# Preparing most of the second half's feed-forward operands during attention, with a DRAM spill and reload

A Trainium2 kernel in Tile, reviewed for correctness before it was run.

## The reference

~~~python
import jax, jax.numpy as jnp
from jax import lax
import numpy as np
D_MODEL = 1024
BATCH = 1
SEQ = 2048
DEPTH = 1
N_HEADS_ATTN = 8
HEAD_DIM = 64
ATTN_WIDTH = N_HEADS_ATTN * HEAD_DIM
IDX_HEADS = 8
IDX_DIM = 32
TOPK_MAX = 256
Q_BLOCK = 128
CONV_WIDTH = D_MODEL - ATTN_WIDTH
CONV_GROUPS = 8
CONV_K = 3
MIX_WIDTH = ATTN_WIDTH + CONV_WIDTH
ROPE_THETA = 500000.0
ROPE_DIM = HEAD_DIM // 4
D_FF = ((-(-8 * D_MODEL // 3)) + 255) // 256 * 256
DEEPNORM_ALPHA = (2.0 * DEPTH) ** 0.25
DEEPNORM_BETA = (8.0 * DEPTH) ** -0.25
EPS = 1e-5
NEG_INF = -1e30
IN_SPLITS = (ATTN_WIDTH, HEAD_DIM, HEAD_DIM, IDX_HEADS * IDX_DIM, IDX_DIM, IDX_HEADS,
             CONV_WIDTH, CONV_WIDTH, CONV_WIDTH)
IN_COLS = sum(IN_SPLITS)
kernel_name = "hymba_dsa_shortconv_deepnorm_adaln"
def rope_tables(seq_len):
    pos = jnp.arange(seq_len, dtype=jnp.float32)
    inv = ROPE_THETA ** (-(jnp.arange(0, ROPE_DIM, 2, dtype=jnp.float32) / ROPE_DIM))
    ang = pos[:, None] * inv[None, :]
    return jnp.cos(ang)[:, None, :], jnp.sin(ang)[:, None, :]
def partial_rope(x, cos, sin):
    cos = cos.astype(x.dtype)
    sin = sin.astype(x.dtype)
    half = ROPE_DIM // 2
    x1, x2, rest = x[..., :half], x[..., half:ROPE_DIM], x[..., ROPE_DIM:]
    return jnp.concatenate([x1 * cos - x2 * sin, x2 * cos + x1 * sin, rest], axis=-1)
def layer_norm(x, g, b):
    xf = x.astype(jnp.float32)
    mu = jnp.mean(xf, axis=-1, keepdims=True)
    var = jnp.mean(jnp.square(xf - mu), axis=-1, keepdims=True)
    y = (xf - mu) * lax.rsqrt(var + EPS) * g.astype(jnp.float32) + b.astype(jnp.float32)
    return y.astype(x.dtype)
def group_rms_norm(x, g, n_groups):
    bsz, s, w = x.shape
    xf = x.astype(jnp.float32).reshape(bsz, s, n_groups, w // n_groups)
    xf = xf * lax.rsqrt(jnp.mean(jnp.square(xf), axis=-1, keepdims=True) + EPS)
    return (xf.reshape(bsz, s, w) * g.astype(jnp.float32)).astype(x.dtype)
def modulate(x, shift, scale):
    return x * (1.0 + scale[:, None, :]) + shift[:, None, :]
def sparse_indexer_attention(q, k, v, qi, ki, wi, k_sel):
    bsz, s, h, dh = q.shape
    n_blk = s // Q_BLOCK
    attn_scale = HEAD_DIM ** -0.5
    key_pos = jnp.arange(s)
    ki32 = ki.astype(jnp.float32)
    def to_blocks(a):
        return jnp.moveaxis(a.reshape((bsz, n_blk, Q_BLOCK) + a.shape[2:]), 1, 0)
    def block_fn(args):
        q_b, qi_b, w_b, t_b = args
        rel = jax.nn.relu(jnp.einsum('bqhd,bsd->bqhs', qi_b.astype(jnp.float32), ki32))
        score = jnp.einsum('bqhs,bqh->bqs', rel, w_b.astype(jnp.float32))
        causal = key_pos[None, :] <= t_b[:, None]
        score = jnp.where(causal[None], score, NEG_INF)
        _, sel = lax.top_k(score, k_sel)
        valid = sel <= t_b[None, :, None]
        kg = jax.vmap(lambda kb, ib: kb[ib])(k, sel)
        vg = jax.vmap(lambda vb, ib: vb[ib])(v, sel)
        logits = jnp.einsum('bqhd,bqkd->bhqk', q_b, kg).astype(jnp.float32) * attn_scale
        logits = jnp.where(valid[:, None], logits, NEG_INF)
        p = jax.nn.softmax(logits, axis=-1).astype(v.dtype)
        return jnp.einsum('bhqk,bqkd->bqhd', p, vg)
    t_blocks = key_pos.reshape(n_blk, Q_BLOCK)
    out = lax.map(block_fn, (to_blocks(q), to_blocks(qi), to_blocks(wi), t_blocks))
    return jnp.moveaxis(out, 0, 1).reshape(bsz, s, h, dh)
def token_mixer(h, w_in, conv_w, attn_norm_g, conv_norm_g, w_out, cos, sin):
    bsz, s, _ = h.shape
    k_sel = min(TOPK_MAX, s // 4)
    proj = h @ w_in
    offsets = np.cumsum(IN_SPLITS)[:-1].tolist()
    q, k, v, qi, ki, wi, gate_b, gate_c, hc = jnp.split(proj, offsets, axis=-1)
    q = partial_rope(q.reshape(bsz, s, N_HEADS_ATTN, HEAD_DIM), cos, sin)
    k = partial_rope(k[:, :, None, :], cos, sin)[:, :, 0, :]
    qi = partial_rope(qi.reshape(bsz, s, IDX_HEADS, IDX_DIM), cos, sin)
    ki = partial_rope(ki[:, :, None, :], cos, sin)[:, :, 0, :]
    wi = wi * (IDX_HEADS ** -0.5 * IDX_DIM ** -0.5)
    attn = sparse_indexer_attention(q, k, v, qi, ki, wi, k_sel).reshape(bsz, s, ATTN_WIDTH)
    attn = group_rms_norm(attn, attn_norm_g, N_HEADS_ATTN)
    u = gate_c * hc
    u_pad = jnp.pad(u, ((0, 0), (CONV_K - 1, 0), (0, 0)))
    conv = sum(conv_w[j] * u_pad[:, j:j + s, :] for j in range(CONV_K))
    conv_out = group_rms_norm(gate_b * conv, conv_norm_g, CONV_GROUPS)
    mixed = jnp.concatenate([attn, conv_out], axis=-1)
    return mixed @ w_out
def swiglu(h, w_gate, w_up, w_down):
    return (jax.nn.silu(h @ w_gate) * (h @ w_up)) @ w_down
def setup_inputs(seed: int = 0) -> dict:
    key = jax.random.key(seed)
    ks = jax.random.split(key, 17)
    n = jax.random.normal
    f32 = jnp.float32
    L = DEPTH
    return {
        "x": n(ks[0], (BATCH, SEQ, D_MODEL), f32),
        "c": n(ks[1], (BATCH, D_MODEL), f32),
        "w_ada": n(ks[2], (L, D_MODEL, 6 * D_MODEL), f32) * (D_MODEL ** -0.5),
        "b_ada": n(ks[3], (L, 6 * D_MODEL), f32) * 0.02,
        "w_in": n(ks[4], (L, D_MODEL, IN_COLS), f32) * (D_MODEL ** -0.5),
        "conv_w": n(ks[5], (L, CONV_K, CONV_WIDTH), f32) * (CONV_K ** -0.5),
        "attn_norm_g": 1.0 + 0.1 * n(ks[6], (L, ATTN_WIDTH), f32),
        "conv_norm_g": 1.0 + 0.1 * n(ks[7], (L, CONV_WIDTH), f32),
        "w_out": n(ks[8], (L, MIX_WIDTH, D_MODEL), f32) * (MIX_WIDTH ** -0.5) * DEEPNORM_BETA,
        "ln1_g": 1.0 + 0.1 * n(ks[9], (L, D_MODEL), f32),
        "ln1_b": 0.02 * n(ks[10], (L, D_MODEL), f32),
        "w_gate": n(ks[11], (L, D_MODEL, D_FF), f32) * (D_MODEL ** -0.5),
        "w_up": n(ks[12], (L, D_MODEL, D_FF), f32) * (D_MODEL ** -0.5),
        "w_down": n(ks[13], (L, D_FF, D_MODEL), f32) * (D_FF ** -0.5) * DEEPNORM_BETA,
        "ln2_g": 1.0 + 0.1 * n(ks[14], (L, D_MODEL), f32),
        "ln2_b": 0.02 * n(ks[15], (L, D_MODEL), f32),
    }
def reference(x, c, w_ada, b_ada, w_in, conv_w, attn_norm_g, conv_norm_g, w_out,
              ln1_g, ln1_b, w_gate, w_up, w_down, ln2_g, ln2_b):
    s = x.shape[1]
    cos, sin = rope_tables(s)
    c_act = jax.nn.silu(c)
    for l in range(DEPTH):
        mod = c_act @ w_ada[l] + b_ada[l]
        sh1, sc1, g1, sh2, sc2, g2 = jnp.split(mod, 6, axis=-1)
        mix = token_mixer(modulate(x, sh1, sc1), w_in[l], conv_w[l], attn_norm_g[l],
                          conv_norm_g[l], w_out[l], cos, sin)
        x = layer_norm(DEEPNORM_ALPHA * x + g1[:, None, :] * mix, ln1_g[l], ln1_b[l])
        ff = swiglu(modulate(x, sh2, sc2), w_gate[l], w_up[l], w_down[l])
        x = layer_norm(DEEPNORM_ALPHA * x + g2[:, None, :] * ff, ln2_g[l], ln2_b[l])
    return x
_drawn_inputs = setup_inputs
def setup_inputs(seed=0):
    import zlib
    import numpy as np
    out = dict(_drawn_inputs(seed))
    spreads = {}
    factors = {'conv_norm_g': 2.842, 'ln1_b': 2.831, 'ln2_b': 2.878, 'attn_norm_g': 2.959}
    for name, (base, spread) in spreads.items():
        noise = np.random.default_rng([zlib.crc32(name.encode()), seed]).standard_normal(out[name].shape)
        drawn = base * np.exp(spread * noise) if base else spread * noise
        out[name] = __import__('jax').numpy.asarray(drawn.astype(out[name].dtype))
    for name, factor in factors.items():
        out[name] = (out[name] * factor).astype(out[name].dtype)
    return out
~~~

## The kernel before

This version passed the check below.

Parts that the change does not touch are left out, as marked.

~~~python
import math
from contextlib import ExitStack
from statistics import NormalDist
import numpy as np
import concourse.bass as bass
import concourse.tile as tile
from concourse import mybir
from concourse._compat import with_exitstack
F32 = mybir.dt.float32
F16 = mybir.dt.float16
BF16 = mybir.dt.bfloat16
I32 = mybir.dt.int32
AF = mybir.ActivationFunctionType
ALU = mybir.AluOpType
AX = mybir.AxisListType
PSUM = bass.MemoryType.PSUM
DRAM = bass.MemoryType.DRAM
P = 128
D = 1024
S = 2048
NB = S // P
KT = D // P
NCH = 4
CH = 512
H = 8
DH = 64
IH = 8
ID = 32
TOPK = 256
DFF = 2816
NF = DFF // P
NP = NF // 2
G1N = 424
ALPHA = 2.0 ** 0.25
EPS = 1e-5
NEG = -1e30
WS = 64.0
SS2 = 2.0 ** 80
WI_SCALE = float(np.float32(IH ** -0.5 * ID ** -0.5)) * SS2
FIRST, MOREX = 7, 9
XB, BB = 5, 3
RAW0, XR, WRB = 8, 3, 3
HNEXT = 3
PULL = 20
TGT = 252.0
NITER = 8
CLIP = 0.04
PROBE = 2
DVE_SHARE = 0.42
GROUPS = [(2, 3, 4, 5), (6, 7, 8), (9, 10)]
LATE = [(11, 12, 13), (14, 15)]
ORDER = [2, 4, 7, 0, 10, 1, 9, 3, 8, 5, 6, 11, 13, 12, 15, 14]
EARLY_ATT = (3, 3, 0)
KEEP, LAG, LB, MB, PB, EARLY, MXP = 3, 2, 2, 4, 5, 1, 400
MIXR = [0, 1, 2, 3]
TAIL = 10
FILL = [4, 2]
HM = (1, 2, 6, 5, 7, 3, 4)
H1V = (7, 5, 6)
H1G = (1, 3, 2)
LASTG = [(10, 1)]
C_ID = 0
C_BLK = 128
C_MASK = 256
C_ROPE_C = 384
C_ROPE_S = C_ROPE_C + NB * 16
C_Z = C_ROPE_S + NB * 16
C_SL = C_Z + NB
C_N = C_SL + NB
C_EXP = C_N + NB
C_IOTA = C_EXP + NB
C_DELTA = C_IOTA + 8
C_END = C_DELTA + 8
# ... lines 74 to 102 left out
def rsqrt(V, pool, dst, src, eps):
    n = dst.shape[1]
    v = pool.tile([P, n], F32, tag=f"rv{n}", name="rv", bufs=2)
    y = pool.tile([P, n], F32, tag=f"ry{n}", name="ry", bufs=2)
    a = pool.tile([P, n], F32, tag=f"rw{n}", name="rw", bufs=2)
    i = pool.tile([P, n], I32, tag=f"ri{n}", name="ri", bufs=2)
# ... lines 109 to 117 left out
def body(ctx: ExitStack, tc: tile.TileContext, A, out, force=False):
    nc = tc.nc
    V, S_, G, T = nc.vector, nc.scalar, nc.gpsimd, nc.tensor
    dma = nc.sync.dma_start
    def dram(name, shape, dt):
        pool = ctx.enter_context(tc.tile_pool(name="d_" + name, bufs=1, space=DRAM))
        return pool.tile(shape, dt, name=name)
    qi_d = [dram(f"qi_d{b}", [P, IH * P], F16) for b in range(NB)]
    q_d = [dram(f"q_d{b}", [P, H * P], F16) for b in range(NB)]
    u_d = [dram(f"u_d{b}", [P, (b + 1) * P], BF16) for b in range(2, NB)]
    s_d = [dram(f"s_d{b}", [P, (b + 1) * P], F32) for b in range(2, NB)]
    m_d = [dram(f"m_d{c}", [P, 4, 4, 2, P], F16) for c in range(NCH)]
    xn_d = [dram(f"xn_d{b}", [P, D], F32) for b in range(NB)]
    h2_d = [dram(f"h2_d{b}", [P, KT * P], F32) for b in range(NB)]
    t_d = {m: dram(f"t_d{m}", [P, 2, 4, CH], F16) for m in HM[3:]}
    g_d2 = [{m: dram(f"gg_d{g}_{m}", [P, 4, NP, 2, P], F16) for m in HM} for g in range(2)]
    cp = ctx.enter_context(tc.tile_pool(name="cp", bufs=1))
    attn = ctx.enter_context(ExitStack())
    kp = attn.enter_context(tc.tile_pool(name="kp", bufs=1))
    ct = kp.tile([P, C_END], F32, name="ct")
    ident = ct[:, C_ID:C_ID + P]
    ident16 = cp.tile([P, P], F16, name="ident16")
    ones = cp.tile([P, P], F32, name="ones")
    G.memset(ones, 1.0)
    epst = cp.tile([P, 1], F32, name="epst")
    G.memset(epst, EPS)
    epsw = cp.tile([P, 1], F32, name="epsw")
    G.memset(epsw, EPS * WS * WS)
    pp = cp.tile([P, 92], F32, name="pp")
# ... lines 147 to 149 left out
    sc2e = cp.tile([P, KT], F32, name="sc2e")
    sh2e = cp.tile([P, KT], F32, name="sh2e")
    g_d = [dram(f"g_d{i}", [P, D], F32) for i in range(2)]
    k1T = kp.tile([P, S], F16, name="k1T")
    k2T = kp.tile([72, S], F16, name="k2T")
    vst = kp.tile([P, NB, 129], F16, name="vst")
    flag = kp.tile([P, NB], F32, name="flag")
    hpa = attn.enter_context(tc.tile_pool(reuse_waits="tile", name="hpa", bufs=1))
    sa = kp.tile([P, KT], F32, name="sa")
    sb = kp.tile([P, KT], F32, name="sb")
    front = ExitStack()
    hp = front.enter_context(tc.tile_pool(reuse_waits="tile", name="hp", bufs=1))
    psf = front.enter_context(tc.tile_pool(reuse_waits="tile", name="psf", bufs=1, space=PSUM))
    scoring = ExitStack()
    psx = scoring.enter_context(tc.tile_pool(reuse_waits="tile", name="psx", bufs=1, space=PSUM, side="right"))
    ca = cp.tile([P, KT], F32, name="ca")
    def bank():
        return psf.tile([P, CH], F32, tag="b", name="b", bufs=BB)
    def tbank():
        return psf.tile([P, 1024], F16, tag="b", name="tb", bufs=BB)
    p1 = ExitStack()
    wp = p1.enter_context(tc.tile_pool(name="wp", bufs=1))
    start = ExitStack()
    rp0 = start.enter_context(tc.tile_pool(name="rp0", bufs=1, side="right"))
    def raw(n, name):
        return rp0.tile([P, n], F32, tag="raw", name=name, bufs=RAW0)
# ... lines 176 to 178 left out
    w1h = wp.tile([P, KT, G1N], F16, name="w1h")
    w1l = wp.tile([P, KT, G1N], F16, name="w1l")
# ... lines 181 to 185 left out
    th = wp.tile([P, KT], F32, name="th")
# ... lines 187 to 191 left out
    def ada_acc(j, q):
        acc = rp0.tile([P, 2 * P], F32, tag="ada", name=f"ada{j}{q}", bufs=2)
        cs = slice(j * D + q * 2 * P, j * D + (q + 1) * 2 * P)
        for h in range(2):
            w = rp0.tile([P, 4, 2 * P], F32, tag="wa", name=f"wa{j}{q}_{h}", bufs=8)
# ... lines 197 to 208 left out
    def ada_rest():
        for j in (3, 4, 2, 5):
            for hh in range(2):
                cs = slice(j * D + hh * CH, j * D + (hh + 1) * CH)
                acc = vp.tile([P, CH], F32, tag="ada", name=f"ada{j}{hh}", bufs=1)
                for kt in range(KT):
                    w = vp.tile([P, CH], F32, tag="cr", name="wa", bufs=3)
# ... lines 216 to 226 left out
                else:
                    bb = vp.tile([P, CH], F32, tag="cr", name=f"adab{j}{hh}", bufs=3)
# ... lines 229 to 233 left out
    mod1 = [wp.tile([P, 2, 2], F32, name=f"mod1{q}") for q in range(4)]
# ... lines 235 to 240 left out
    def new_h(c):
        return [(hpa if c < 2 else hp).tile([P, KT, CH], F16, tag=f"{x}{c}", name=f"{x}{c}", bufs=1) for x in ("hi", "lo")]
    def make_h(c):
        hi, lo = new_h(c)
        for k in range(KT):
            r = wp.tile([P, CH], F32, tag="xr", name=f"xr{c}_{k}", bufs=XR)
# ... lines 247 to 251 left out
    i1 = kp.tile([P, P], BF16, name="i1")
    i4 = i1.unsqueeze(1).broadcast_to([P, 4, P])
    u01 = kp.tile([P, P], BF16, name="u01")
    hts = [new_h(0), new_h(1)]
    first = {b: bank() if b < BB else psx.tile([P, CH], F32, tag="x", name=f"first{b}", bufs=XB) for b in range(FIRST)}
    def take_mod(q):
        pa = psx.tile([P, CH], F32, tag="x", name=f"pa{q}", bufs=XB)
# ... lines 259 to 295 left out
    tk = tks.enter_context(tc.tile_pool(name="tk", bufs=1, side="right", reuse_waits="tile"))
    tb_ = scoring.enter_context(tc.tile_pool(name="tb_", bufs=1, side="right", reuse_waits="tile"))
    tie = tb_.tile([P, S], F16, name="tie")
    dma(tie, A["ties"])
    kiT = tb_.tile([P, S], F16, name="kiT")
    wis = tb_.tile([P, NB, IH], F32, name="wis")
    def rope(E, pool, t16, nh, b):
        cosb = ct[:, C_ROPE_C + b * 16:C_ROPE_C + (b + 1) * 16].unsqueeze(1).broadcast_to([P, nh, 16])
        sinb = ct[:, C_ROPE_S + b * 16:C_ROPE_S + (b + 1) * 16].unsqueeze(1).broadcast_to([P, nh, 16])
        ra = pool.tile([P, 10, 16], F32, tag="ra", name="ra", bufs=2)[:, 0:nh]
        rb = pool.tile([P, 10, 16], F32, tag="rb", name="rb", bufs=2)[:, 0:nh]
# ... lines 307 to 310 left out
    def proj1(b):
# ... lines 312 to 318 left out
        t1 = wp.tile([P, G1N], F32, tag="t1", name=f"t1_{b}", bufs=2)
        S_.activation(t1, ps[:, 0:G1N], AF.Copy, scale=1.0 / WS)
        R = t1[:, 0:320].rearrange("p (h d) -> p h d", d=32)
        rope(V, wp, R[:, :, 0:16], 10, b)
        V.tensor_scalar(wis[:, b], t1[:, 416:424], WI_SCALE, None, op0=ALU.mult)
        ks = wp.tile([P, 328], F16, tag="ks", name=f"ks{b}", bufs=2)
# ... lines 325 to 346 left out
        qs = wp.tile([P, IH, 4, ID], F16, tag="qs", name=f"qs{b}", bufs=2)
# ... lines 348 to 352 left out
    def put_qT(pool, qs, dst, name):
# ... lines 354 to 356 left out
        qT = pool.tile([P, IH, P], F16, tag="qT", name=name, bufs=1)
        S_.activation(qT.rearrange("p h t -> p (h t)"), tq, AF.Copy)
        dma(dst, qT)
    def projq(b, hi, lo):
# ... lines 361 to 363 left out
        t2 = qp.tile([P, H, DH], F32, tag="t2", name=f"t2_{b}", bufs=2)
        S_.activation(t2, ps.rearrange("p (h d) -> p h d", d=DH), AF.Copy, scale=1.0 / WS)
        rope(V, qp, t2[:, :, 0:16], 8, b)
        qs = qp.tile([P, H, 2, DH], F16, tag="qs", name=f"qq{b}", bufs=2)
# ... lines 368 to 371 left out
    def get_qT(b):
        qT = tb_.tile([P, IH, P], F16, tag="qTr", name=f"qTr{b}", bufs=2)
        dma(qT.rearrange("p h t -> p (h t)"), qi_d[b])
        return qT
    def relu_of(b, h, k0, n, qT, tag, bufs):
        r = tb_.tile([P, 1024], F32, tag=tag, name=tag, bufs=bufs)
        for i in range(0, n, CH):
            ps = psx.tile([P, CH], F32, tag="x", name="xs", bufs=XB)
# ... lines 380 to 389 left out
    def topk(blocks, scs):
        nb = len(blocks)
        b0 = blocks[0]
        def sm(name, k=1):
            return tk.tile([P, k, nb], F32, tag=f"{name}", name=f"{name}{b0}", bufs=2)
        def cst(c):
            return ct[:, c + b0:c + b0 + nb]
        st6 = tk.tile([P, nb, 6], F32, tag="st6", name=f"st6_{b0}")
        mv = tk.tile([P, nb, 2], F32, tag="mv", name=f"mv_{b0}")
        for i in range(nb):
            m = 2 * TOPK if blocks[i] >= 4 else TOPK
            head = tk.tile([P, 2 * TOPK], F32, tag="sp", name="head")[:, 0:m]
# ... lines 402 to 410 left out
        ends = tk.tile([P, 2, 2, nb], F32, tag="ends", name=f"ends{b0}", bufs=2)
# ... lines 412 to 432 left out
        for it in range(NITER):
            for i, b in enumerate(blocks):
                n = (b + 1) * P
                n1 = n - n2
                j1 = tk.tile([P, 1024], BF16, tag="j1", name="j1", bufs=1)
                j2 = tk.tile([P, 1216], BF16, tag="j2", name="j2", bufs=1)
# ... lines 439 to 474 left out
        r, thr, m8 = sm("rk")[:, 0], sm("thr")[:, 0], tk.tile([P, nb, 8], F32, tag="m8", name=f"m8{b0}")
        ri = tk.tile([P, nb], I32, tag="ri_", name=f"ri{b0}")
        V.tensor_scalar(ri, hi[:, 1], n2 / 2.0 + 0.25, None, op0=ALU.add)
        V.tensor_scalar(r, ri, -1.0, float(TOPK), op0=ALU.mult, op1=ALU.add)
        for i, b in enumerate(blocks):
            n = (b + 1) * P
            sp = tk.tile([P, S], F32, tag="sp", name="sp", bufs=1)
# ... lines 482 to 485 left out
            pick = tk.tile([P, 8], F32, tag="pick", name="pick")
# ... lines 487 to 489 left out
            u = tk.tile([P, S], BF16, tag="u", name="u", bufs=1)
# ... lines 491 to 497 left out
    def scores():
        parts = []
        for gi, blocks in enumerate(groups):
            for b in blocks:
                for k0 in range(0, (b + 1) * P, 1024):
                    parts.append((gi, b, k0, min(1024, (b + 1) * P - k0)))
        qts = {}
        def ahead(i):
            if i < len(parts) and parts[i][1] not in qts:
                qts[parts[i][1]] = get_qT(parts[i][1])
        searches = []
        def search():
            while searches:
                try:
                    next(searches[0])
# ... lines 513 to 515 left out
            return False
        while ready[0] < 2:
            yield
        ahead(0)
        cur = -1
        for i, (gi, b, k0, n) in enumerate(parts):
            if gi != cur and gi < early:
                cur = gi
                while len(searches) > 1:
                    search()
                    yield
                big_t = tb_.tile([P, sum(x + 1 for x in groups[gi]) * P], F32, tag=f"sc{gi % 2}", name=f"sc{gi}")
                col = 0
                scs = []
            if k0 == 0:
# ... lines 531 to 534 left out
                else:
                    sc = tb_.tile([P, S], F32, tag="scl", name=f"scl{b}", bufs=1)[:, 0:(b + 1) * P]
            while i + 1 < len(parts) and ready[0] < parts[i + 1][1]:
                yield
            ahead(i + 1)
            for _ in weighted(b, sc, k0, n, qts[b]):
                search()
                yield
            if k0 + n == (b + 1) * P:
# ... lines 544 to 546 left out
                if gi < early and b == groups[gi][-1]:
                    searches.append(topk(groups[gi], scs))
        while search():
            yield
    settled = set()
    def late_topk(pool):
        for blocks in LATE:
            big_t = pool.tile([P, max(sum(x + 1 for x in g) for g in LATE) * P], F32, tag="scb", name=f"scb{blocks[0]}")
            scs, col = [], 0
            for b in blocks:
                scs.append(big_t[:, col:col + (b + 1) * P])
                col += (b + 1) * P
                dma(scs[-1], s_d[b - 2])
            yield from topk(blocks, scs)
            settled.update(blocks)
            yield
# ... lines 563 to 575 left out
    def run_jobs(jobs, done=None):
        live = []
        for i, j in enumerate(jobs + [None] * 4):
            for g in ([j] if j is not None else []) + live[:]:
                try:
                    next(g)
                    if g is j:
                        live.append(g)
                except StopIteration:
                    live.remove(g)
                    if done is not None:
                        done[0] = jobs.index(g)
            yield i
            pull(PULL)
    p4 = ExitStack()
    wqp = p4.enter_context(tc.tile_pool(name="wqp", bufs=1, side="right", reuse_waits="tile"))
    wqh = wqp.tile([P, KT, 512], F16, name="wqh")
    wql = wqp.tile([P, KT, 512], F16, name="wql")
    def load_wq():
        for k in range(KT):
            r = wp.tile([P, CH], F32, tag="xr", name=f"wqr{k}", bufs=XR)
            dma(r, A["w1"][k * P:(k + 1) * P, G1N:936])
            split_w(wqh[:, k], wql[:, k], r)
    for b in range(FIRST, MOREX):
        if b == 8:
            hts.append(make_h(2))
        first[b] = psx.tile([P, CH], F32, tag="x", name=f"first{b}", bufs=XB)
# ... lines 603 to 610 left out
    wca = p2.enter_context(tc.tile_pool(name="wca", bufs=1, reuse_waits="tile"))
    def load_wc(t, pool, raw_):
        a = pool.tile([P, KT, 384], F16, tag="wch", name=f"wch{t}")
        b = pool.tile([P, KT, 384], F16, tag="wcl", name=f"wcl{t}")
# ... lines 615 to 620 left out
    qp = p3.enter_context(tc.tile_pool(name="qp", reuse_waits="tile", bufs=1))
    wcs = []
    for i in run_jobs([projq(b, *hts[b // 4]) for b in range(NB)]):
        if i == 4:
            wcs.append(load_wc(0, wca, lambda: qp.tile([P, CH], F32, tag="qr", name="qr", bufs=3)))
    p3.close()
    p4.close()
    vp = p2.enter_context(tc.tile_pool(name="vp", reuse_waits="tile", bufs=1))
    halo = vp.tile([P, 4, 2], F32, name="halo")
    G.memset(halo, 0.0)
    def cv(name, dt=F32, n=CH):
        return vp.tile([P, n], dt, tag=name, name=name, bufs=2)
    def conv(c, t, hi, lo, wh, wl):
# ... lines 634 to 663 left out
        m = vp.tile([P, 4, 2, P], F16, tag="m", name="m", bufs=2)
# ... lines 665 to 668 left out
    class Ring:
# ... lines 670 to 674 left out
        def drop(self, pool):
            self.slots = [x for x in self.slots if x[0] is not pool]
            self.i = 0
        def __call__(self, name):
            pool, n = self.slots[self.i % len(self.slots)]
            self.i += 1
            return pool.tile(self.shape, self.dt, tag=self.tag, name=name, bufs=n)
    def root(pool, dst, src, scale, eps):
        n = dst.shape[1]
        v, y, a = (pool.tile([P, n], F32, tag=f"r{x}{n}", name=f"r{x}", bufs=2) for x in "vyw")
# ... lines 685 to 689 left out
        V.tensor_scalar(v, src, -0.5 * scale, -0.5 * (eps or 0.0), op0=ALU.mult, op1=ALU.add)
        V.tensor_tensor(a, y, y, op=ALU.mult)
        V.tensor_tensor(a, a, v, op=ALU.mult)
        V.scalar_tensor_tensor(dst, a, 1.5, y, op0=ALU.add, op1=ALU.mult)
    wo = [], []
    def out_weights(pool):
        for x, tag in ((0, "hi"), (1, "lo")):
            for i in range(2):
                wo[x].append(hpa.tile([P, 4, D], F16, tag=f"{tag}{i}", name=f"wo{tag}{i}", bufs=1))
        g1b = pool.tile([P, D], F32, name="g1b")
        dma(g1b, g_d[0])
# ... lines 701 to 703 left out
        for k in range(KT):
            for hh in range(2):
                ns = slice(hh * CH, (hh + 1) * CH)
                r = pool.tile([P, CH], F32, tag="wr", name="wr", bufs=WRB)
# ... lines 708 to 711 left out
    def attention(pool=None, background=None, at_block=None, at_end=None):
# ... lines 713 to 715 left out
        qsts, q2s, uas = Ring("qst", [P, H, P], F16), Ring("q2", [72, H, P], F16), Ring("ua", [P, S], BF16)
        if pool is not None:
            for r in (qsts, q2s, uas):
                r.add(pool, 2)
        def open_aq():
            aq[0] = aw.enter_context(tc.tile_pool(name="aq", reuse_waits="tile", bufs=1))
# ... lines 722 to 724 left out
        psm = at.enter_context(tc.tile_pool(name="psm", reuse_waits="tile", bufs=1, space=PSUM, side="right"))
        def mbank():
            return psm.tile([P, CH], F32, tag="m", name="m", bufs=MB)
# ... lines 728 to 741 left out
        def maxima(b, qst, q2, u):
            n_all = (b + 1) * P
            nck = (n_all + 511) // 512
            mp = sp[0].tile([P, H, 4], F32, tag="mp", name=f"mp{b}", bufs=2)
            for h in range(H):
                for j in range(nck):
# ... lines 748 to 750 left out
                    jk = sp[0].tile([P, CH], BF16, tag="jk", name="jk", bufs=1)
# ... lines 752 to 754 left out
            mx = sp[0].tile([P, 72], F32, tag="mx", name=f"mx{b}", bufs=2)
# ... lines 756 to 762 left out
            pc = sp[0].tile([P, P], F32, tag="pc", name=f"pc{b}", bufs=1)
# ... lines 764 to 767 left out
        def weigh(b, kt, qst, q2, u):
            ksl = slice(kt * P, (kt + 1) * P)
            parts = []
            for g in range(2):
                hs = slice(g * 4, g * 4 + 4)
                pl_ = psa.tile([P, CH], F32, tag="l", name="l", bufs=LB)
# ... lines 774 to 776 left out
                p32 = aq[0].tile([P, CH], F32, tag="p32", name="p32", bufs=pb_)
                ph = aq[0].tile([P, CH], F16, tag="ph", name="ph", bufs=2 * lag + 2)
                pr = aq[0].tile([P, CH], F16, tag="pr", name="pr", bufs=2 * lag + 2)
                S_.activation(p32, pl_, AF.Exp, scale=DH ** -0.5)
                S_.activation(ph, p32, AF.Copy)
                for i in range(0, CH, CH // 2):
                    G.tensor_tensor(pr[:, i:i + CH // 2], p32[:, i:i + CH // 2], ph[:, i:i + CH // 2], op=ALU.subtract)
                parts.append((ph, pr))
            return parts
        def values(b, kt, po, *parts):
            for h in range(H):
                g, hh = h // 4, h % 4
                ph, pr = parts[g]
                o = po[:, g, hh * 65:hh * 65 + 65]
                lhs = ph[:, hh * P:(hh + 1) * P]
# ... lines 792 to 794 left out
        def finish(b, po):
            ov = aq[0].tile([P, 2, 4, 65], F32, tag="ov", name=f"ov{b}", bufs=two)
            S_.activation(ov, po[:, :, 0:260].rearrange("p g (h d) -> p g h d", d=65), AF.Copy)
            o3 = ov.rearrange("p g h d -> p (g h) d")
            sq = aq[0].tile([P, H, DH], F32, tag="asq", name=f"asq{b}", bufs=1)
            V.tensor_tensor(sq, o3[:, :, 0:64], o3[:, :, 0:64], op=ALU.mult)
            ms = ap.tile([P, 2, H], F32, tag="ms", name=f"ms{b}", bufs=2)
# ... lines 802 to 805 left out
            on = ap.tile([P, H, DH], F32, tag="on", name=f"on{b}", bufs=three)
            V.tensor_tensor(on, o3[:, :, 0:64], ms[:, 0].unsqueeze(2).broadcast_to([P, H, DH]), op=ALU.mult)
            return on
        def mix(b, on, x, mc):
# ... lines 810 to 813 left out
            ah = ap.tile([P, 4, P], F16, tag="ah", name=f"ah{b}", bufs=two)
            al = ap.tile([P, 4, P], F16, tag="al", name=f"al{b}", bufs=two)
# ... lines 816 to 819 left out
            z = ap.tile([P, D], F32, tag="z", name=f"z{b}", bufs=1)
            st = ap.tile([P, 2, 6], F32, tag="st", name=f"st{b}", bufs=2)
# ... lines 822 to 835 left out
            mv = ap.tile([P, 2], F32, tag="mv", name=f"mvl{b}", bufs=2)
            V.bn_aggr(mv, st.rearrange("p a b -> p (a b)"))
            rs = ap.tile([P, 1], F32, tag="rs", name=f"rs{b}", bufs=2)
# ... lines 839 to 843 left out
            h2 = ap.tile([P, KT, P], F32, tag="h2", name=f"h2_{b}", bufs=1)
# ... lines 845 to 849 left out
                    kk = hh * 4 + k
                    S_.activation(h2[:, kk], ps[:, k * P:(k + 1) * P], AF.Identity, scale=sa[:, kk:kk + 1],
                                  bias=sb[:, kk:kk + 1])
                yield
            dma(h2_d[b], h2.rearrange("p k t -> p (k t)"))
            yield
        MIXN = 15
        def urgent(job, n):
            with tc.high_priority(offset=MXP):
                advance(job, n)
        def advance(job, n):
            while n > 0 and job[0] is not None:
                try:
                    next(job[0])
                    n -= 1
                    job[1] -= 1
                except StopIteration:
                    job[0] = None
        steps = [(p, b, kt) for p, b in enumerate(ORDER) for kt in range(b + 1)]
        held, peaks, tiles_, outs_, mixes = {}, {}, {}, {}, []
        def peak(p):
            if p < NB:
                b = ORDER[p]
                while background is not None and any(b in g for g in LATE) and b not in settled:
                    next(background)
                held[p] = loads(b)
                peaks[p] = [maxima(b, *held[p]), H * ((b + 4) // 4) + 1]
        if pool is not None:
            peak(0)
            urgent(peaks[0], 999)
# ... lines 880 to 884 left out
        ap = at.enter_context(tc.tile_pool(name="ap", reuse_waits="tile", bufs=1))
        psa = at.enter_context(tc.tile_pool(name="psa", reuse_waits="tile", bufs=1, space=PSUM))
# ... lines 887 to 893 left out
        for i in range(len(steps) + lag):
            if i < len(steps):
                p, b, kt = steps[i]
                left = b - kt
                if kt == 0:
                    while mixes and mixes[0][2] <= p - keep:
                        advance(mixes.pop(0), 999)
                    if look or p:
                        peak(p + look)
                    urgent(peaks.pop(p), 999)
                    if at_block is not None:
                        at_block(p)
                    mc = ap.tile([P, 4, 2, P], F16, tag="mc", name=f"mc{b}", bufs=keep)
                    dma(mc, m_d[b // 4][:, b % 4])
                    x = ap.tile([P, D], F32, tag="x", name=f"x{b}", bufs=keep)
# ... lines 909 to 911 left out
            if i >= lag:
                pp_, pb, pk = steps[i - lag]
                if pk == 0:
                    po = psa.tile([P, 2, CH], F32, tag="o", name=f"o{pb}", bufs=1)
# ... lines 916 to 920 left out
            if i < len(steps):
                if background is not None:
                    next(background, None)
                near, far = peaks.get(p + 1), peaks.get(p + 2)
                if near is not None:
                    n = -(-near[1] // max(left - EARLY, 1))
                    if far is not None:
                        n = max(n, -(-(near[1] + far[1]) // max(left + ORDER[p + 1] - EARLY, 1)))
                    k = min(n, near[1]) if near[0] is not None else 0
                    urgent(near, k)
                    if far is not None and n > k:
                        urgent(far, n - k)
                for _ in range(MIXR[min(len(mixes), 3)]):
# ... lines 934 to 937 left out
        aw.close()
        fill = at_end(mbank) if at_end is not None else iter(())
        while len(mixes) > 1:
            advance(mixes.pop(0), 999)
        for _ in range(FILL[0]):
# ... lines 943 to 945 left out
            next(fill, None)
        advance(mixes[0], 999)
        for _ in fill:
            pass
        at.close()
    late = [None]
    ff = ctx.enter_context(ExitStack())
    wring = Ring("w", [P, 2, CH], F16)
    raws = Ring("fr", [P, CH], F32)
    sums = Ring("ws", [P, CH], F32)
    temps = Ring("t", [P, CH], F32)
# ... lines 957 to 979 left out
    RIGHT = (1, 7, 5, 6, 2, 4, 3)
    MATS = ("wg", "wu")
# ... lines 982 to 985 left out
    BLOCKS = ((0, 0), (0, 1), (1, 0), (1, 1))
    def prep_w(p, W, ops=HM, first=BLOCKS, then={}):
        R, Y = {}, {}
# ... lines 989 to 993 left out
        yield
        for m in HM:
            if m in then:
                load(*then[m])
            for mat in MATS:
                if m == 6 and len(ops) > 1:
                    Y[mat] = sums(f"y{mat}{p}")
                elif m not in ops:
                    continue
                x = left(G, [R.get((mat, *rh)) for rh in BLOCKS], Y.get(mat), m)
                if m in ops:
                    W[mat, m] = w = wring(f"w{mat}{p}_{m}")
                    split_w(w[:, 0], w[:, 1], x)
            yield
    HT = [{}, {}]
    def prep_h(grp):
        for i in range(4):
            b = []
            for k in range(2):
                for t in range(2):
                    x = raws(f"hr{grp}{i}{t}{k}")
                    dma(x, h2_d[grp * 8 + t * 4 + i][:, k * CH:(k + 1) * CH])
                    b.append(x)
            y = sums(f"yh{grp}{i}")
            for m in RIGHT:
                x = right(V if grp and m in H1V else G, b, y, m)
                kept = HT[grp].get(m)
                if kept is None:
                    o = outs(f"ht{grp}{i}_{m}").rearrange("p a x t -> p (a x t)").rearrange("p (x n) -> p x n", x=2)
                    hi, lo = o[:, 0], o[:, 1]
                else:
                    hi, lo = (kept[:, z, i].rearrange("p k t -> p (k t)") for z in range(2))
                S_.activation(hi, x, AF.Copy)
                (G if grp and m in H1G else V).tensor_tensor(lo, x, hi, op=ALU.subtract)
                if kept is None:
                    dma(t_d[m][:, :, i], o)
                yield
    def held_h(pool, grp, ms):
        for m in ms:
            HT[grp][m] = pool.tile([P, 2, 4, 4, P], F16, name=f"h{grp}_{m}")
    fe = [None]
    early_h = [None]
    W0 = {}
    def after_late():
        yield from late[0]
        while fe[0] is None:
            yield
        yield from prep_w(0, W0, (1, 2, 6, 5), ((0, 1), (0, 0), (1, 0)), {6: (1, 1)})
        yield from prep_h(0)
    def at_block(p):
        if p == NB - 3:
            for _ in late[0]:
                pass
            tks.close()
            fe[0] = ff.enter_context(tc.tile_pool(name="fe", bufs=1, side="right", reuse_waits="tile"))
# ... lines 1049 to 1051 left out
            pool = early_h[0].enter_context(tc.tile_pool(name="feh", bufs=1, side="right", reuse_waits="tile"))
            held_h(pool, 0, HM[:3])
    def multiply(ps, w, h):
        n = 0
# ... lines 1056 to 1065 left out
    def hidden1(bank_, W, h, u, v, g11, space, later=False):
        for m in HM[:4]:
            for x, mat in enumerate(MATS):
                ps = bank_()
# ... lines 1070 to 1072 left out
                elif m == 2:
                    c = space("c", x)
                    V.tensor_tensor(c, ps, u[x], op=ALU.add)
                    if not later:
                        gated(g11, c, x)
                elif m == 6:
# ... lines 1079 to 1089 left out
    def hidden2(bank_, W, h, u, v, g11, p, grp):
        g = [g11, None, None, None]
        put_g(p, grp, 1, g11)
        for m in HM[4:]:
            gm = prods(f"g{grp}{p}_{m}")
            for x, mat in enumerate(MATS):
# ... lines 1096 to 1119 left out
    def head(bank_):
        yield from hidden1(bank_, W0, HT[0], heads["u"], heads["v"], heads["g"],
                           lambda k, x: heads["c"][x] if k == "c" else heads["v"][x], True)
    fi = cp.tile([1, 1], I32, name="fi")
    few_s = ff.enter_context(ExitStack())
    def unsettled(bank_):
        for _ in ahead:
            pass
        heads["u"] = [temps(f"u{x}") for x in range(2)]
        heads["g"] = prods("g11")
        held_h(early_h[0].enter_context(tc.tile_pool(name="fel", bufs=1, side="right", reuse_waits="tile")), 0, HM[3:])
        few = few_s.enter_context(tc.tile_pool(name="few", bufs=1, side="right", reuse_waits="tile"))
        heads["v"] = [few.tile([P, CH], F32, name=f"v{x}") for x in range(2)]
        wring.add(few, 4)
        for m in HM[3:]:
            dma(HT[0][m].rearrange("p x a k t -> p (x a k t)"), t_d[m].rearrange("p x a n -> p (x a n)"))
        for _ in prep_w(0, W0, (7, 3), ((0, 0), (1, 0), (1, 1)), {3: (0, 1)}):
            pass
        heads["c"] = heads["g"], sums("c11")
        return flags(bank_)
    def flags(bank_):
        fl = cp.tile([P, 1], F32, name="fl")
        fx = cp.tile([P, NB - 2], F32, name="fx")
# ... lines 1143 to 1146 left out
        V.tensor_scalar(fi, pf[0:1, 0:1], 1.0 if force else 0.0, 1.0, op0=ALU.add, op1=ALU.min)
        yield from head(bank_)
    prev = None
    ada = ada_rest()
    for t in range(4):
        for c in range(NCH):
            if c == 1 and t < 3:
                wcs.append(load_wc(t + 1, wca if t % 2 else vp, lambda: vp.tile([P, CH], F32, tag="cr", name="cr", bufs=3)))
            g = conv(c, t, *hts[c], *wcs[t])
            for j in range(3):
                if (t, c, j) == EARLY_ATT:
                    pull(100000)
                    scoring.close()
                    a0 = tks.enter_context(tc.tile_pool(name="a0", bufs=1, side="right", reuse_waits="tile"))
                    tc_ = tks.enter_context(tc.tile_pool(name="tc_", bufs=1, side="right", reuse_waits="tile"))
                    late[0] = late_topk(tc_)
                    ahead = after_late()
                    att = attention(a0, ahead, at_block, unsettled)
                    next(att)
                    weights = out_weights(a0)
                    for _ in weights:
                        pass
                next(g)
                if j == 0 and prev is not None:
                    for _ in prev:
                        pass
                pull(PULL)
                next(ada, None)
            prev = g
    for _ in prev:
        pass
    for _ in ada:
        pass
    p2.close()
    front.close()
    for _ in att:
        pass
    rv = nc.values_load(fi[0:1, 0:1], min_val=0, max_val=1)
    with tc.If(rv > 0):
        general_topk(tc, A, s_d, u_d)
        for _ in attention():
            pass
        for _ in prep_h(0):
            pass
        with tc.tile_pool(name="ps2", bufs=1, space=PSUM) as ps2:
            for _ in head(lambda: ps2.tile([P, CH], F32, tag="f", name="f", bufs=4)):
                pass
    attn.close()
    psb = ctx.enter_context(tc.tile_pool(name="psb", reuse_waits="tile", bufs=1, space=PSUM))
    def fbank():
        return psb.tile([P, CH], F32, tag="f", name="f", bufs=8)
    hid = ExitStack()
    fp = hid.enter_context(tc.tile_pool(name="fp", reuse_waits="tile", bufs=1))
    held_h(fp, 1, HM)
    for r, n in ((wring, 2), (raws, 2), (sums, 2), (temps, 6), (prods, 4), (outs, 4)):
        r.add(fp, n)
    for _ in prep_w(0, W0, (4,), ((1, 1),)):
        pass
    Ws = W0
    wd_tiles = {}
    def wd_slots(R):
        for n in range(24):
            yield R.tile([P, 2, CH], F16, name=f"wdr{n}")
# ... lines 1210 to 1214 left out
        while True:
            yield fo[0].tile([P, 2, CH], F16, name=f"wdo{n}")
            n += 1
    def prep_wd():
        R = ff.enter_context(tc.tile_pool(name="fw", bufs=1, side="right", reuse_waits="tile"))
# ... lines 1220 to 1234 left out
                yield p
    rows = {}
    fo = [None]
    gpool = [None]
    pwd = prep_wd()
    second = prep_h(1)
    for p in range(NP):
        nxt = {}
        pw = prep_w(p + 1, nxt) if p + 1 < NP else iter(())
        for grp in range(2):
            if p == 0 and grp == 0:
# ... lines 1246 to 1249 left out
            else:
                u, v = [temps(f"u{grp}{p}_{x}") for x in range(2)], {}
                g11 = prods(f"g11_{grp}{p}")
                for i, _ in enumerate(hidden1(fbank, Ws, HT[grp], u, v, g11, lambda k, x: temps(f"{k}h{grp}{p}_{x}"))):
                    if grp == 1 and i % 2:
                        if i == 1:
                            next(pw, None)
                        next(pw, None)
            for i, _ in enumerate(hidden2(fbank, Ws, HT[grp], u, v, g11, p, grp)):
                if grp == 1 and i % 2 and p:
                    next(pw, None)
                if p == 0 and grp == 0 and i == 0:
                    for _ in second:
                        pass
            if p == NP - 1 and grp == 0:
                early_h[0].close()
                for _ in range(24):
                    next(pwd)
        if p == 0:
            few_s.close()
            fq = hid.enter_context(tc.tile_pool(name="fq", reuse_waits="tile", bufs=1))
            wring.slots[8:12] = [(fq, 4)] * 4
        for _ in pw:
            pass
        Ws = nxt
    hid.close()
# ... lines 1276 to 1278 left out
    fo[0] = ctx.enter_context(tc.tile_pool(name="fo", reuse_waits="tile", bufs=1))
    def load_rows():
        for name, src, scale in (("l1g", A["ln1_g"], ALPHA * WS), ("l1b", A["ln1_b"], ALPHA * WS), ("l2g", A["ln2_g"], None),
                                 ("l2b", A["ln2_b"], None), ("g2b", g_d[1], None)):
            rows[name] = []
            for hh in range(2):
                t_ = prods("l1g0") if (name, hh) == ("l1g", 0) else fo[0].tile([P, CH], F32, name=f"{name}{hh}")
                dma(t_, src[0:1, hh * CH:(hh + 1) * CH].broadcast_to([P, CH]))
                if scale is not None:
                    V.tensor_scalar(t_, t_, scale, None, op0=ALU.mult)
                rows[name].append(t_)
    def second_norm(b, z, st):
        mv = fo[0].tile([P, 2], F32, tag="mv", name=f"fmv{b}", bufs=2)
        V.bn_aggr(mv, st.rearrange("p a b -> p (a b)"))
        rs = fo[0].tile([P, 1], F32, tag="rs", name=f"frs{b}", bufs=2)
        nm = fo[0].tile([P, 1], F32, tag="nm", name=f"fnm{b}", bufs=2)
# ... lines 1295 to 1316 left out
    PIECES = ((0, 4), (4, 8), (8, 11))
    def down(q, m, ps, p0, p1_):
        g = gpool[0].tile([P, 4, 2, P], F16, tag="gi", name=f"gi{q}_{m}{p0}", bufs=4)[:, 0:p1_ - p0]
        dma(g, g_d2[q // 4][m][:, q % 4, p0:p1_])
        for p in range(p0, p1_):
            while (HM[-1], p) not in wd_tiles or (HM[-2], p) not in wd_tiles:
                next(pwd)
            for n, (x, y) in enumerate(((0, 0), (0, 1), (1, 0))):
                T.matmul(ps, g[:, p - p0, x], wd_tiles[m, p][:, y], start=p == 0 and n == 0,
                         stop=p == NP - 1 and n == 2)
    for q in range(8):
        blocks = (q // 4 * 8 + q % 4, q // 4 * 8 + q % 4 + 4)
        banks = {}
        if q == 0:
            banks = {m: fbank() for m in HM}
            for piece in PIECES:
                for m in HM:
                    down(q, m, banks[m], *piece)
            load_rows()
        z = [raws(f"z{q}{k}") for k in range(4)]
        u = temps(f"du{q}")
        sts = [fo[0].tile([P, 2, 6], F32, tag="st6", name=f"fst{b}", bufs=3) for b in blocks]
        for m in HM:
# ... lines 1340 to 1358 left out
            if k is not None:
# ... lines 1360 to 1365 left out
                else:
                    E = V if (q, m) == (7, 3) else G
# ... lines 1368 to 1372 left out
def general_topk(tc, A, s_d, u_d):
    nc = tc.nc
    V, G, dma = nc.vector, nc.gpsimd, nc.sync.dma_start
    with tc.tile_pool(name="gp", bufs=1) as gp:
        bt = gp.tile([P, 31], I32, name="bt", bufs=1)
        dma(bt, A["bits"])
        for b in range(2, NB):
            n = (b + 1) * P
            s = gp.tile([P, S], F32, tag="s", name=f"gs{b}")[:, 0:n]
            dma(s, s_d[b - 2])
            cur = gp.tile([P, 1], I32, tag="cur", name=f"cur{b}")
            cand = gp.tile([P, 1], I32, tag="cand", name=f"cand{b}")
            cnt = gp.tile([P, 1], F32, tag="cnt", name=f"cnt{b}")
            ok = gp.tile([P, 1], F32, tag="ok", name=f"ok{b}")
            j = gp.tile([P, S], F32, tag="j", name=f"gj{b}")[:, 0:n]
# ... lines 1388 to 1398 left out
            gt = gp.tile([P, S], F32, tag="gt", name=f"gt{b}")[:, 0:n]
            eq = gp.tile([P, S], F32, tag="eq", name=f"eq{b}")[:, 0:n]
# ... lines 1401 to 1406 left out
            u = gp.tile([P, S], BF16, tag="u", name=f"gu{b}")[:, 0:n]
            V.tensor_scalar(u, j, -NEG, NEG, op0=ALU.mult, op1=ALU.add)
            dma(u_d[b - 2], u)
_INS = ["x", "c", "w_ada", "b_ada", "w_in", "conv_w", "attn_norm_g", "conv_norm_g", "w_out", "ln1_g", "ln1_b",
# ... lines 1411 to 1430 left out
def kernel(**inputs):
    import concourse.bacc as bacc
    from concourse.bass_utils import run_bass_kernel_spmd
    arrays = layout({n: np.asarray(inputs[n]) for n in _INS})
    nc = bacc.Bacc("TRN2", target_bir_lowering=False, num_devices=1)
    A = {n: nc.dram_tensor("in_" + n, a.shape, mybir.dt.from_np(a.dtype), kind="ExternalInput").ap()
         for n, a in arrays.items()}
    out = nc.dram_tensor("out_x", (S, D), F32, kind="ExternalOutput").ap()
# ... lines 1439 to 1443 left out
~~~

## The change

The seven operand combinations of the second token group (`prep_h(1)`) used to be built wholly inside the feed-forward phase. This version builds three of its four parts earlier, as background work chained behind the first group's preparation during attention, and spills them to new DRAM tiles `t1_d`. They are reloaded into `HT[1]` once that pool opens, and only the part holding the last attention block is still computed in place. A `mixed` set makes each part wait until both of its `h2_d` blocks have been emitted.

~~~diff
--- before.py
+++ after.py
@@ -1,6 +1,7 @@
 import math
 from contextlib import ExitStack
+from itertools import chain
 from statistics import NormalDist
 import numpy as np
 import concourse.bass as bass
 import concourse.tile as tile
@@ -129,8 +130,9 @@
     m_d = [dram(f"m_d{c}", [P, 4, 4, 2, P], F16) for c in range(NCH)]
     xn_d = [dram(f"xn_d{b}", [P, D], F32) for b in range(NB)]
     h2_d = [dram(f"h2_d{b}", [P, KT * P], F32) for b in range(NB)]
     t_d = {m: dram(f"t_d{m}", [P, 2, 4, CH], F16) for m in HM[3:]}
+    t1_d = {m: dram(f"t1_d{m}", [P, 2, 4, CH], F16) for m in HM}
     g_d2 = [{m: dram(f"gg_d{g}_{m}", [P, 4, NP, 2, P], F16) for m in HM} for g in range(2)]
     cp = ctx.enter_context(tc.tile_pool(name="cp", bufs=1))
     attn = ctx.enter_context(ExitStack())
     kp = attn.enter_context(tc.tile_pool(name="kp", bufs=1))
@@ -691,8 +693,9 @@
         V.tensor_tensor(a, y, y, op=ALU.mult)
         V.tensor_tensor(a, a, v, op=ALU.mult)
         V.scalar_tensor_tensor(dst, a, 1.5, y, op0=ALU.add, op1=ALU.mult)
     wo = [], []
+    mixed = set()
     def out_weights(pool):
         for x, tag in ((0, "hi"), (1, "lo")):
             for i in range(2):
                 wo[x].append(hpa.tile([P, 4, D], F16, tag=f"{tag}{i}", name=f"wo{tag}{i}", bufs=1))
@@ -851,8 +854,9 @@
                     S_.activation(h2[:, kk], ps[:, k * P:(k + 1) * P], AF.Identity, scale=sa[:, kk:kk + 1],
                                   bias=sb[:, kk:kk + 1])
                 yield
             dma(h2_d[b], h2.rearrange("p k t -> p (k t)"))
+            mixed.add(b)
             yield
         MIXN = 15
         def urgent(job, n):
             with tc.high_priority(offset=MXP):
@@ -947,8 +951,9 @@
         advance(mixes[0], 999)
         for _ in fill:
             pass
         at.close()
+    H1PARTS = [i for i in (1, 0, 3, 2) if ORDER[-1] % 4 != i]
     late = [None]
     ff = ctx.enter_context(ExitStack())
     wring = Ring("w", [P, 2, CH], F16)
     raws = Ring("fr", [P, CH], F32)
@@ -1005,10 +1010,12 @@
                     W[mat, m] = w = wring(f"w{mat}{p}_{m}")
                     split_w(w[:, 0], w[:, 1], x)
             yield
     HT = [{}, {}]
-    def prep_h(grp):
-        for i in range(4):
+    def prep_h(grp, parts=range(4)):
+        for i in parts:
+            while not {grp * 8 + i, grp * 8 + 4 + i} <= mixed:
+                yield
             b = []
             for k in range(2):
                 for t in range(2):
                     x = raws(f"hr{grp}{i}{t}{k}")
@@ -1025,9 +1032,9 @@
                     hi, lo = (kept[:, z, i].rearrange("p k t -> p (k t)") for z in range(2))
                 S_.activation(hi, x, AF.Copy)
                 (G if grp and m in H1G else V).tensor_tensor(lo, x, hi, op=ALU.subtract)
                 if kept is None:
-                    dma(t_d[m][:, :, i], o)
+                    dma((t1_d if grp else t_d)[m][:, :, i], o)
                 yield
     def held_h(pool, grp, ms):
         for m in ms:
             HT[grp][m] = pool.tile([P, 2, 4, 4, P], F16, name=f"h{grp}_{m}")
@@ -1160,9 +1167,10 @@
                     a0 = tks.enter_context(tc.tile_pool(name="a0", bufs=1, side="right", reuse_waits="tile"))
                     tc_ = tks.enter_context(tc.tile_pool(name="tc_", bufs=1, side="right", reuse_waits="tile"))
                     late[0] = late_topk(tc_)
                     ahead = after_late()
-                    att = attention(a0, ahead, at_block, unsettled)
+                    other = prep_h(1, H1PARTS)
+                    att = attention(a0, chain(ahead, other), at_block, unsettled)
                     next(att)
                     weights = out_weights(a0)
                     for _ in weights:
                         pass
@@ -1180,14 +1188,18 @@
     p2.close()
     front.close()
     for _ in att:
         pass
+    for _ in other:
+        pass
     rv = nc.values_load(fi[0:1, 0:1], min_val=0, max_val=1)
     with tc.If(rv > 0):
         general_topk(tc, A, s_d, u_d)
         for _ in attention():
             pass
         for _ in prep_h(0):
+            pass
+        for _ in prep_h(1, H1PARTS):
             pass
         with tc.tile_pool(name="ps2", bufs=1, space=PSUM) as ps2:
             for _ in head(lambda: ps2.tile([P, CH], F32, tag="f", name="f", bufs=4)):
                 pass
@@ -1199,8 +1211,11 @@
     fp = hid.enter_context(tc.tile_pool(name="fp", reuse_waits="tile", bufs=1))
     held_h(fp, 1, HM)
     for r, n in ((wring, 2), (raws, 2), (sums, 2), (temps, 6), (prods, 4), (outs, 4)):
         r.add(fp, n)
+    for m in HM:
+        for i in H1PARTS:
+            dma(HT[1][m][:, :, i].rearrange("p x k t -> p x (k t)"), t1_d[m][:, :, i])
     for _ in prep_w(0, W0, (4,), ((1, 1),)):
         pass
     Ws = W0
     wd_tiles = {}
@@ -1236,9 +1251,9 @@
     rows = {}
     fo = [None]
     gpool = [None]
     pwd = prep_wd()
-    second = prep_h(1)
+    second = prep_h(1, [i for i in range(4) if i not in H1PARTS])
     for p in range(NP):
         nxt = {}
         pw = prep_w(p + 1, nxt) if p + 1 < NP else iter(())
         for grp in range(2):
~~~

## The check

The check is the build for the chip, then a run in the instruction-level simulator with its race detector on. The run must end, and the outputs must be finite and agree with the reference within bounds. The ways it can end:

A. it passes
B. a data race: two accesses to the same memory (SBUF, PSUM or DRAM) that nothing orders, a PSUM bank conflict among them
C. a semaphore race: a wait that different increments can meet, or an increment or clear that is not ordered with a wait and can change what the wait sees
D. deadlock or hang: instructions wait on each other for ever, whether the build finds the cycle, the simulator stops, or the run times out
E. NaN or inf turns up in an output or on the way
F. wrong values: finite, but they differ from the reference by more than the check allows
G. a read of memory that was never written or still holds another tile's data, or an access out of bounds
H. the build refuses the kernel: no space, an operand or instruction that the hardware rules do not allow, or a check of the builder such as low-precision accumulation
I. the chip stops the program with an error

## The review, before the run

**Part selection.** `ORDER[-1]` is 14 and 14 % 4 is 2, so `H1PARTS` is [1, 0, 3] and `second` takes [2]. The parts need blocks {9,13}, {8,12}, {11,15} and {10,14}. All four parts are covered exactly once.

**Order through DRAM.** `mixed.add(b)` follows `dma(h2_d[b], ...)` in program order, so every `h2_d` load is traced after its store and Tile orders the pair. `t1_d` is a DRAM pool tile like `t_d`. It is rewritten inside the `If` and reloaded afterwards. Safe.

**Layout.** `o` is [P, 2, 512] and `t1_d[m][:, :, i]` is [P, 2, 512]. The reload target `HT[1][m][:, :, i]`, flattened over `k t`, has the same shape and order as the `kept` path. dtypes match (F16). Part 2 fills the remaining slice before group 1 is multiplied. No uninitialised read found.

**Waits at trace time.** Group 0 is fully mixed by p=13, because mixes up to p=10 are drained there and block 6 is p=10. `for _ in ahead` therefore cannot spin. `for _ in other` runs after all mixes have been drained. Safe.

**Numerics.** The arithmetic and the engine choice per `m` are unchanged. Safe.

**PSUM.** The moved code touches none.

**Shared rings: the place that deserves the least trust.** Previously `unsettled` drained the whole background before its own `prep_w(0, W0, (7, 3), ...)`. Now it drains only `ahead`, so `other` may be suspended while holding ring tiles.

Count the background trips after `at_block(13)` opens `fe`. `next(background, None)` runs once per step: 13 (block 12) + 16 (block 15) + 15 (block 14) = 44.
- `prep_w(0, W0, (1, 2, 6, 5), ...)` yields 1 + 7 = 8 times.
- `prep_h(0)` yields 4 × 7 = 28 times, reaching trip 36.
- Part 1 of `other` takes trips 37 to 43. Block 13 was mixed by p=15.
- Trip 44 starts part 0. Block 12 has had about 30 steps of mixing, so it is in `mixed`. The trip loads four `raws` tiles, names `y`, handles `m=1` and yields.

At the loop's end, part 0 holds four `raws` tiles. `RIGHT` begins 1, 7, 5, 6. `H1V = (7, 5, 6)` and the Winograd pattern indicate that 1, 2 and 3 are plain blocks, so `y` is first written at m=7. That write is not traced until `for _ in other`, after attention.

Next, `unsettled` traces `prep_w` with `((0,0),(1,0),(1,1))` for two matrices, which is six `raws` tiles. The staged `then` load, plus the later addition of 2 slots for an eight-block load, implies that `fe` has six `raws` slots. Two are free, and they go to the two (0,0) tiles. The (1,0) load must wait for a tile of part 0.

All four part 0 tiles are still read by combinations that go through `y`: B12 and B22 at m=7, B11 at m=6, B21 at m=4. None can be released before `y` is written.

`y` comes from `sums`, and so do `Y[mat] = sums(...)` at m=6 and `c11`, both written earlier in the code. Tiles of one tag get their first writes in code order, so `y` must follow `Y`. `Y` is A21 + A22 − A11, which needs the stalled (1,0) and (1,1) loads.

The cycle is: `raws` (1,0) → release of part 0's tiles → first write of `y` → first write of `Y` → `raws` (1,0). Reordering ready work does not break it, because every link is a data, slot or tag-order dependency. Had the suspension fallen after m=7, `y` would already hold its slot and part 0 could have finished out of order.

The doubt that remains is in the omitted lines: the exact `raws` count in `fe`, and the bodies of `left` and `right`.

**Later use.** Inside the `If`, `prep_h(0)` and `prep_h(1, H1PARTS)` run to completion one after the other, so no part stays half open. `second` does likewise.

Chances: A 0.24, B 0.03, C 0.01, D 0.64, E 0.01, F 0.02, G 0.02, H 0.03, I 0.00.

Forecast: D

## The result

The version deadlocked.

~~~text
DeadlockException: Deadlock detected!
Tile wg0_10_17185 (needed by I-17186, InstDMACopy from kernel.py::989) is waiting for a slot of tag 'fr' of pool 'fe' (bufs=6); all of that tag's slots are held by hr1000_17071, hr1001_17075, hr1010_17073, hr1011_17077, wg0_00_17181, wu0_00_17183.
If the tiles on a line above must be live at the same time, raise bufs= for their tag or give some of them another tag.
  line 1454, in kernel: with tile.TileContext(nc, schedule_with_timeline_sim=True) as tc:
~~~

## The repair

A later version passed the same check. Against the failing version:

~~~diff
--- before.py
+++ after.py
@@ -689,18 +689,19 @@
         else:
             S_.activation(a, src, AF.Ln, scale=scale, bias=epsw)
         S_.activation(y, a, AF.Exp, scale=-0.5)
         V.tensor_scalar(v, src, -0.5 * scale, -0.5 * (eps or 0.0), op0=ALU.mult, op1=ALU.add)
         V.tensor_tensor(a, y, y, op=ALU.mult)
         V.tensor_tensor(a, a, v, op=ALU.mult)
         V.scalar_tensor_tensor(dst, a, 1.5, y, op0=ALU.add, op1=ALU.mult)
     wo = [], []
     mixed = set()
+    begun = [False]
     def out_weights(pool):
         for x, tag in ((0, "hi"), (1, "lo")):
             for i in range(2):
                 wo[x].append(hpa.tile([P, 4, D], F16, tag=f"{tag}{i}", name=f"wo{tag}{i}", bufs=1))
         g1b = pool.tile([P, D], F32, name="g1b")
         dma(g1b, g_d[0])
         V.tensor_tensor(sa, ln1g, sc2e, op=ALU.mult)
         V.tensor_tensor(sb, ln1b, sc2e, op=ALU.mult)
         V.tensor_tensor(sb, sb, sh2e, op=ALU.add)
@@ -1009,35 +1010,37 @@
                 if m in ops:
                     W[mat, m] = w = wring(f"w{mat}{p}_{m}")
                     split_w(w[:, 0], w[:, 1], x)
             yield
     HT = [{}, {}]
     def prep_h(grp, parts=range(4)):
         for i in parts:
             while not {grp * 8 + i, grp * 8 + 4 + i} <= mixed:
                 yield
+            begun[0] = True
             b = []
             for k in range(2):
                 for t in range(2):
                     x = raws(f"hr{grp}{i}{t}{k}")
                     dma(x, h2_d[grp * 8 + t * 4 + i][:, k * CH:(k + 1) * CH])
                     b.append(x)
             y = sums(f"yh{grp}{i}")
             for m in RIGHT:
                 x = right(V if grp and m in H1V else G, b, y, m)
                 kept = HT[grp].get(m)
                 if kept is None:
                     o = outs(f"ht{grp}{i}_{m}").rearrange("p a x t -> p (a x t)").rearrange("p (x n) -> p x n", x=2)
                     hi, lo = o[:, 0], o[:, 1]
                 else:
                     hi, lo = (kept[:, z, i].rearrange("p k t -> p (k t)") for z in range(2))
                 S_.activation(hi, x, AF.Copy)
                 (G if grp and m in H1G else V).tensor_tensor(lo, x, hi, op=ALU.subtract)
+                begun[0] = m != RIGHT[-1]
                 if kept is None:
                     dma((t1_d if grp else t_d)[m][:, :, i], o)
                 yield
     def held_h(pool, grp, ms):
         for m in ms:
             HT[grp][m] = pool.tile([P, 2, 4, 4, P], F16, name=f"h{grp}_{m}")
     fe = [None]
     early_h = [None]
     W0 = {}
@@ -1126,18 +1129,20 @@
     heads = {}
     def head(bank_):
         yield from hidden1(bank_, W0, HT[0], heads["u"], heads["v"], heads["g"],
                            lambda k, x: heads["c"][x] if k == "c" else heads["v"][x], True)
     fi = cp.tile([1, 1], I32, name="fi")
     few_s = ff.enter_context(ExitStack())
     def unsettled(bank_):
         for _ in ahead:
             pass
+        while begun[0]:
+            next(other)
         heads["u"] = [temps(f"u{x}") for x in range(2)]
         heads["g"] = prods("g11")
         held_h(early_h[0].enter_context(tc.tile_pool(name="fel", bufs=1, side="right", reuse_waits="tile")), 0, HM[3:])
         few = few_s.enter_context(tc.tile_pool(name="few", bufs=1, side="right", reuse_waits="tile"))
         heads["v"] = [few.tile([P, CH], F32, name=f"v{x}") for x in range(2)]
         wring.add(few, 4)
         for m in HM[3:]:
             dma(HT[0][m].rearrange("p x a k t -> p (x a k t)"), t_d[m].rearrange("p x a n -> p (x a n)"))
         for _ in prep_w(0, W0, (7, 3), ((0, 0), (1, 0), (1, 1)), {3: (0, 1)}):
~~~

## Which parts matter

Each of these was run through the same check:

- only the part of the repair at lines 698 to 698 (from `def out_weights(pool):`) of the failing version: deadlocked, as before
- the repair without its part at lines 1018 to 1018 (from `b = []`) of the failing version: passed the check
- the repair without its part at lines 1135 to 1135 (from `heads["u"] = [temps(f"u{x}") for x in range(2)]`) of the failing version: deadlocked, as before

## Why

**Fault.** `unsettled` is called from `fill = at_end(mbank)` and begins with `for _ in ahead: pass`. Before the change `ahead` was the whole background, so no `prep_h` part could be open at that point. With `chain(ahead, other)` the generator `other` may be suspended inside a part, and `unsettled` goes on to name more tiles of the same rings.

**Where it is suspended.** After `at_block` opens `fe` at p = 13, `next(background, None)` runs 13 + 16 + 15 = 44 times.
- By the printed yields, `prep_w` takes 8 and `prep_h(0)` takes 28.
- Part 1 of `other` takes 7, which makes 43.
- Trip 44 opens part 0, loads four `raws` tiles, handles m = 1 and yields.

The message agrees. It lists `hr1000`, `hr1001`, `hr1010` and `hr1011`, which are group 1, part 0, and no tile of part 1.

**The slots.** In code order the four `hr10..` loads come first, numbered 17071 to 17077. Next come `wg0_00_17181` and `wu0_00_17183`, loaded by the `prep_w(0, W0, (7, 3), ...)` in `unsettled`. That makes six, and the tool prints `bufs=6` for tag `fr` of pool `fe`. The next load, `wg0_10_17185`, is the waiter. The remaining readers of the `hr10..` tiles come later still, in `for _ in other` after attention.

**Why it is a cycle.** Later position alone does not block, because ready work may be reordered. The two weight tiles stay held while their combinations need blocks that are not yet loaded, of which the waiter is one. The four part 0 tiles stay held until their readers among m = 7, 5, 6, 2, 4 and 3 have run. Something in those steps must depend on the stalled `prep_w`, and the message does not print that half. Two candidates fit the visible code:
- `y` comes from `sums`. If it is first written after m = 1, its first write follows that of `Y[mat]` in code order, and `Y[mat]` appears to need the missing blocks.
- `left` and `right` each return an operand `x`. If both take it from one ring, such as `temps`, the first writes of part 0's operands follow those of the stalled `prep_w` in code order.

The bodies of `left` and `right` are left out, so the choice is not settled.

**Repair.** The line that cures it is `while begun[0]:` / `next(other)`, placed right after `for _ in ahead`. It traces the six remaining steps of part 0 before `unsettled` names anything, so the readers of the four tiles precede the waiter in code order and no longer depend on it. Without this part the kernel deadlocked as before. It reorders the work, so it removes the cycle and does not merely silence the check.

`begun[0] = m != RIGHT[-1]` tells that loop when to stop. At every yield inside a part it is True until the last m, so the loop ends at the part boundary and never spins on `mixed`. No run removes this line alone. With `begun[0] = True` still present and this line gone, the flag would never clear (not run).

`begun[0] = True` is redundant, because the other assignment sets the flag before the first yield inside the part. The run without it passed. `begun = [False]` is only the definition, and alone it still deadlocked.

Raising `bufs`, as the tool suggests, was not run. Four held tiles plus the six of `((0, 0), (1, 0), (1, 1))` for two matrices make ten before the staged `(0, 1)` load.

## On a chip

The build stopped while scheduling, so no program was produced that could reach a chip. The half that the message prints is one of real slots and data; both candidates for the other half also rest on the order in which Tile gives slots to tiles of one tag. The Trainium skill page "Debugging Trainium Hangs" gives an unsatisfiable set of dependencies as a cause of hangs, which is what such an order would amount to if it were issued; that was not run.

## The review in hindsight

The forecast was right, and the review named the place and the half of the mechanism that the message prints. The deciding step was noticing that `unsettled` "drains only `ahead`, so `other` may be suspended while holding ring tiles", followed by the count of 44 trips that left part 0 open after m = 1. The slot count of six, the two (0,0) holders and the stalled (1,0) load all match the message tile for tile.

One link was stated more firmly than the printed code allows. The review presents `y` behind `Y` in `sums` as the return path and says every link is a dependency or tag order, but that rests on when `right` first writes `y`. The closing doubt does mention the omitted bodies of `left` and `right`. The message shows only the `raws` half and does not confirm the `sums` half. The review also did not consider a ring that `left` and `right` may share for their results, such as `temps`, as another possible return path.

## What to carry to other kernels

When background work is split into several generators, find every place that drained the old whole and check what the undrained remainder can hold there. Count the trips to see at which yield it stops, then add its live tiles to those the next code needs from the same tag and compare the sum with `bufs`. Finishing the open part before naming new tiles puts the releasing readers ahead of the waiter in code order; here the repair without that drain still deadlocked.
